# Tail of the layer-0 latent attention: the last head pair's value products per query tile, and the place of the last modulation-projection item

A Trainium2 kernel in raw Bass, reviewed for correctness before it was run.

## The reference

~~~python
import math
import jax, jax.numpy as jnp
from jax import lax
import numpy as np
D_MODEL = 1024
BATCH = 1
SEQ = 128
DEPTH = 2
DEC_BATCH = 1
DEC_SEQ = 512
PAST_LEN = 128
GRID_W = 64
Q_BLOCK = 128
EPS = 1e-6
ROPE_THETA = 10000.0
N_MLA = (DEPTH + 1) // 2
N_GQA = DEPTH // 2
MLA_HEADS = 16
MLA_NOPE = 64
MLA_ROPE = 32
MLA_V = 64
Q_LORA = 384
KV_LORA = 256
KV_DIM = KV_LORA + MLA_ROPE
MLA_SCALE = 1.0 / math.sqrt(MLA_NOPE + MLA_ROPE)
GQA_HEADS = 16
GQA_KV_HEADS = 4
GQA_GROUP = GQA_HEADS // GQA_KV_HEADS
GQA_HEAD_DIM = 64
GQA_SCALE = 1.0 / math.sqrt(GQA_HEAD_DIM)
N_GROUPS = 4
EXPERTS_PER_GROUP = 4
N_EXPERTS = N_GROUPS * EXPERTS_PER_GROUP
TOP_K = 2
EXPERT_FF = 256
kernel_name = "hybrid_mla_gqa_hmoe_diffusion_step"
def rms_norm(x, g):
    xf = x.astype(jnp.float32)
    y = xf * lax.rsqrt(jnp.mean(xf * xf, axis=-1, keepdims=True) + EPS)
    return (y * g.astype(jnp.float32)).astype(x.dtype)
def modulate(h, shift, scale):
    return h * (1 + scale[:, None, :]) + shift[:, None, :]
def axial_rope_tables(n_tokens, rot_dim, dtype):
    rows = n_tokens // GRID_W
    t = jnp.arange(rows * GRID_W)
    row = (t // GRID_W).astype(jnp.float32)
    col = (t % GRID_W).astype(jnp.float32)
    axis_dim = rot_dim // 2
    inv = jnp.power(ROPE_THETA, -jnp.arange(0, axis_dim, 2, dtype=jnp.float32) / axis_dim)
    ang = jnp.concatenate([row[:, None] * inv, col[:, None] * inv], axis=-1)
    return jnp.cos(ang).astype(dtype), jnp.sin(ang).astype(dtype)
def apply_rope(x, cos, sin):
    xp = x.reshape(x.shape[:-1] + (x.shape[-1] // 2, 2))
    x0, x1 = xp[..., 0], xp[..., 1]
    c = cos[None, :, None, :]
    s = sin[None, :, None, :]
    return jnp.stack([x0 * c - x1 * s, x0 * s + x1 * c], axis=-1).reshape(x.shape)
def block_attention(q, k, v, scale):
    B, Tq = q.shape[:2]
    nb = Tq // Q_BLOCK
    qb = q.reshape((B, nb, Q_BLOCK) + q.shape[2:]).swapaxes(0, 1)
    def one_block(qblk):
        s = jnp.einsum('bqhgd,bkhd->bhgqk', qblk, k).astype(jnp.float32) * scale
        p = jax.nn.softmax(s, axis=-1).astype(v.dtype)
        return jnp.einsum('bhgqk,bkhe->bqhge', p, v)
    out = lax.map(one_block, qb)
    return out.swapaxes(0, 1).reshape((B, Tq) + out.shape[3:])
def mla_project(h, w_dq, g_q, w_uq, w_dkv, g_kv):
    B, T, _ = h.shape
    q = (rms_norm(h @ w_dq, g_q) @ w_uq).reshape(B, T, MLA_HEADS, MLA_NOPE + MLA_ROPE)
    kv = h @ w_dkv
    c_kv = rms_norm(kv[..., :KV_LORA], g_kv)
    return q[..., :MLA_NOPE], q[..., MLA_NOPE:], c_kv, kv[..., KV_LORA:]
def mla_attend(q_nope, q_pe, keys, w_uk, w_uv, w_o):
    B, T = q_nope.shape[:2]
    q_lat = jnp.einsum('bthn,chn->bthc', q_nope, w_uk)
    q = jnp.concatenate([q_lat, q_pe], axis=-1)[:, :, None]
    k = keys[:, :, None, :]
    v = keys[:, :, None, :KV_LORA]
    o = block_attention(q, k, v, MLA_SCALE)[:, :, 0]
    o = jnp.einsum('bthc,chv->bthv', o, w_uv).reshape(B, T, MLA_HEADS * MLA_V)
    return o @ w_o
def gqa_project(h, w_qkv, g_q, g_k):
    B, T, _ = h.shape
    qkv = h @ w_qkv
    nq = GQA_HEADS * GQA_HEAD_DIM
    nk = GQA_KV_HEADS * GQA_HEAD_DIM
    q = rms_norm(qkv[..., :nq].reshape(B, T, GQA_HEADS, GQA_HEAD_DIM), g_q)
    k = rms_norm(qkv[..., nq:nq + nk].reshape(B, T, GQA_KV_HEADS, GQA_HEAD_DIM), g_k)
    v = qkv[..., nq + nk:].reshape(B, T, GQA_KV_HEADS, GQA_HEAD_DIM)
    return q, k, v
def gqa_attend(q, k, v, w_o):
    B, T = q.shape[:2]
    qg = q.reshape(B, T, GQA_KV_HEADS, GQA_GROUP, GQA_HEAD_DIM)
    o = block_attention(qg, k, v, GQA_SCALE).reshape(B, T, GQA_HEADS * GQA_HEAD_DIM)
    return o @ w_o
def hier_moe(h, w_group, b_group, w_exp, b_exp, w_gate, w_up, w_down):
    B, T, D = h.shape
    xt = h.reshape(B * T, D)
    N = xt.shape[0]
    g_prob = jax.nn.softmax((xt @ w_group).astype(jnp.float32) + b_group.astype(jnp.float32), axis=-1)
    g_w, g_idx = lax.top_k(g_prob, 1)
    e_logits = ((xt @ w_exp).astype(jnp.float32) + b_exp.astype(jnp.float32)).reshape(N, N_GROUPS, EXPERTS_PER_GROUP)
    idx = jnp.broadcast_to(g_idx[:, :, None], (N, 1, EXPERTS_PER_GROUP))
    e_in = jnp.take_along_axis(e_logits, idx, axis=1)[:, 0]
    e_val, e_idx = lax.top_k(e_in, TOP_K)
    e_w = jax.nn.softmax(e_val, axis=-1) * g_w
    expert_id = g_idx * EXPERTS_PER_GROUP + e_idx
    combine = jnp.sum(jax.nn.one_hot(expert_id, N_EXPERTS, dtype=jnp.float32) * e_w[..., None], axis=1)
    hid = jax.nn.silu(jnp.einsum('nd,edf->nef', xt, w_gate)) * jnp.einsum('nd,edf->nef', xt, w_up)
    hid = hid * combine[:, :, None].astype(hid.dtype)
    out = jnp.einsum('nef,efd->nd', hid, w_down)
    return out.reshape(B, T, D)
def setup_inputs(seed: int = 0) -> dict:
    key = jax.random.key(seed)
    ks = iter(jax.random.split(key, 40))
    f32 = jnp.float32
    D = D_MODEL
    def nrm(shape, scale):
        return scale * jax.random.normal(next(ks), shape, f32)
    def gain(shape):
        return 1.0 + 0.05 * jax.random.normal(next(ks), shape, f32)
    return {
        "x_prompt": nrm((BATCH, SEQ, D), 1.0),
        "x_sample": nrm((DEC_BATCH, DEC_SEQ, D), 1.0),
        "cache_mla": nrm((DEC_BATCH, N_MLA, PAST_LEN, KV_DIM), 1.0),
        "cache_gqa": nrm((DEC_BATCH, N_GQA, PAST_LEN, 2, GQA_KV_HEADS, GQA_HEAD_DIM), 1.0),
        "c": nrm((DEC_BATCH, D), 1.0),
        "c_ctx": nrm((D,), 1.0),
        "ada_w": nrm((DEPTH, D, 6 * D), 0.5 * D ** -0.5),
        "ada_b": nrm((DEPTH, 6 * D), 0.01),
        "norm_mix": gain((DEPTH, D)),
        "norm_ffn": gain((DEPTH, D)),
        "mla_w_dq": nrm((N_MLA, D, Q_LORA), D ** -0.5),
        "mla_q_norm": gain((N_MLA, Q_LORA)),
        "mla_w_uq": nrm((N_MLA, Q_LORA, MLA_HEADS * (MLA_NOPE + MLA_ROPE)), Q_LORA ** -0.5),
        "mla_w_dkv": nrm((N_MLA, D, KV_DIM), D ** -0.5),
        "mla_kv_norm": gain((N_MLA, KV_LORA)),
        "mla_w_uk": nrm((N_MLA, KV_LORA, MLA_HEADS, MLA_NOPE), KV_LORA ** -0.5),
        "mla_w_uv": nrm((N_MLA, KV_LORA, MLA_HEADS, MLA_V), KV_LORA ** -0.5),
        "mla_w_o": nrm((N_MLA, MLA_HEADS * MLA_V, D), (MLA_HEADS * MLA_V) ** -0.5),
        "gqa_w_qkv": nrm((N_GQA, D, (GQA_HEADS + 2 * GQA_KV_HEADS) * GQA_HEAD_DIM), D ** -0.5),
        "gqa_q_norm": gain((N_GQA, GQA_HEAD_DIM)),
        "gqa_k_norm": gain((N_GQA, GQA_HEAD_DIM)),
        "gqa_w_o": nrm((N_GQA, GQA_HEADS * GQA_HEAD_DIM, D), (GQA_HEADS * GQA_HEAD_DIM) ** -0.5),
        "moe_w_group": nrm((DEPTH, D, N_GROUPS), D ** -0.5),
        "moe_b_group": nrm((DEPTH, N_GROUPS), 0.01),
        "moe_w_expert": nrm((DEPTH, D, N_EXPERTS), D ** -0.5),
        "moe_b_expert": nrm((DEPTH, N_EXPERTS), 0.01),
        "moe_w_gate": nrm((DEPTH, N_EXPERTS, D, EXPERT_FF), D ** -0.5),
        "moe_w_up": nrm((DEPTH, N_EXPERTS, D, EXPERT_FF), D ** -0.5),
        "moe_w_down": nrm((DEPTH, N_EXPERTS, EXPERT_FF, D), EXPERT_FF ** -0.5),
        "final_norm": gain((D,)),
    }
def reference(x_prompt, x_sample, cache_mla, cache_gqa, c, c_ctx,
              ada_w, ada_b, norm_mix, norm_ffn,
              mla_w_dq, mla_q_norm, mla_w_uq, mla_w_dkv, mla_kv_norm, mla_w_uk, mla_w_uv, mla_w_o,
              gqa_w_qkv, gqa_q_norm, gqa_k_norm, gqa_w_o,
              moe_w_group, moe_b_group, moe_w_expert, moe_b_expert, moe_w_gate, moe_w_up, moe_w_down,
              final_norm):
    n_lat = x_sample.shape[1]
    cos_mla, sin_mla = axial_rope_tables(n_lat, MLA_ROPE, x_sample.dtype)
    cos_gqa, sin_gqa = axial_rope_tables(n_lat, GQA_HEAD_DIM, x_sample.dtype)
    xp, xs = x_prompt, x_sample
    mla_states, gqa_states = [], []
    for l in range(DEPTH):
        j = l // 2
        mod_p = (jax.nn.silu(c_ctx) @ ada_w[l] + ada_b[l])[None]
        mod_s = jax.nn.silu(c) @ ada_w[l] + ada_b[l]
        sh_a_p, sc_a_p, gt_a_p, sh_m_p, sc_m_p, gt_m_p = jnp.split(mod_p, 6, axis=-1)
        sh_a_s, sc_a_s, gt_a_s, sh_m_s, sc_m_s, gt_m_s = jnp.split(mod_s, 6, axis=-1)
        hp = modulate(rms_norm(xp, norm_mix[l]), sh_a_p, sc_a_p)
        hs = modulate(rms_norm(xs, norm_mix[l]), sh_a_s, sc_a_s)
        if l % 2 == 0:
            prm = (mla_w_dq[j], mla_q_norm[j], mla_w_uq[j], mla_w_dkv[j], mla_kv_norm[j])
            qn_p, qpe_p, ckv_p, kpe_p = mla_project(hp, *prm)
            keys_p = jnp.concatenate([ckv_p, kpe_p], axis=-1)
            mix_p = mla_attend(qn_p, qpe_p, keys_p, mla_w_uk[j], mla_w_uv[j], mla_w_o[j])
            mla_states.append(keys_p)
            qn_s, qpe_s, ckv_s, kpe_s = mla_project(hs, *prm)
            qpe_s = apply_rope(qpe_s, cos_mla, sin_mla)
            kpe_s = apply_rope(kpe_s[:, :, None], cos_mla, sin_mla)[:, :, 0]
            keys_s = jnp.concatenate([cache_mla[:, j], jnp.concatenate([ckv_s, kpe_s], axis=-1)], axis=1)
            mix_s = mla_attend(qn_s, qpe_s, keys_s, mla_w_uk[j], mla_w_uv[j], mla_w_o[j])
        else:
            q_p, k_p, v_p = gqa_project(hp, gqa_w_qkv[j], gqa_q_norm[j], gqa_k_norm[j])
            mix_p = gqa_attend(q_p, k_p, v_p, gqa_w_o[j])
            gqa_states.append(jnp.stack([k_p, v_p], axis=2))
            q_s, k_s, v_s = gqa_project(hs, gqa_w_qkv[j], gqa_q_norm[j], gqa_k_norm[j])
            q_s = apply_rope(q_s, cos_gqa, sin_gqa)
            k_s = apply_rope(k_s, cos_gqa, sin_gqa)
            k_all = jnp.concatenate([cache_gqa[:, j, :, 0], k_s], axis=1)
            v_all = jnp.concatenate([cache_gqa[:, j, :, 1], v_s], axis=1)
            mix_s = gqa_attend(q_s, k_all, v_all, gqa_w_o[j])
        xp = xp + gt_a_p[:, None, :] * mix_p
        xs = xs + gt_a_s[:, None, :] * mix_s
        moe_prm = (moe_w_group[l], moe_b_group[l], moe_w_expert[l], moe_b_expert[l],
                   moe_w_gate[l], moe_w_up[l], moe_w_down[l])
        hp = modulate(rms_norm(xp, norm_ffn[l]), sh_m_p, sc_m_p)
        hs = modulate(rms_norm(xs, norm_ffn[l]), sh_m_s, sc_m_s)
        xp = xp + gt_m_p[:, None, :] * hier_moe(hp, *moe_prm)
        xs = xs + gt_m_s[:, None, :] * hier_moe(hs, *moe_prm)
    y_prompt = rms_norm(xp, final_norm)
    y_sample = rms_norm(xs, final_norm)
    new_mla = jnp.stack(mla_states, axis=1)
    new_gqa = jnp.stack(gqa_states, axis=1)
    return (y_prompt, y_sample, new_mla, new_gqa)
_drawn_inputs = setup_inputs
def setup_inputs(seed=0):
    import zlib
    import numpy as np
    out = dict(_drawn_inputs(seed))
    spreads = {}
    factors = {'cache_mla': 4.451,
     'cache_gqa': 5.08,
     'ada_b': 3.662,
     'mla_q_norm': 8.0,
     'gqa_q_norm': 8.0,
     'moe_b_group': 5.744,
     'moe_b_expert': 8.0}
    for name, (base, spread) in spreads.items():
        noise = np.random.default_rng([zlib.crc32(name.encode()), seed]).standard_normal(out[name].shape)
        drawn = base * np.exp(spread * noise) if base else spread * noise
        out[name] = __import__('jax').numpy.asarray(drawn.astype(out[name].dtype))
    for name, factor in factors.items():
        out[name] = (out[name] * factor).astype(out[name].dtype)
    return out
~~~

## The kernel before

This version passed the check below.

Parts that the change does not touch are left out, as marked.

~~~python
from contextlib import ExitStack
import numpy as np
import concourse.bass as bass
from concourse import mybir
F32 = mybir.dt.float32
I32 = mybir.dt.int32
ALU = mybir.AluOpType
ACT = mybir.ActivationFunctionType
AX = mybir.AxisListType
ds = bass.ds
P = 128
D = 1024
KD = D // P
NTILE = 5
LAT = NTILE - 1
NKEYT = 6
KEYS = NKEYT * P
LKEYS = 5 * P
EPS = 1e-6
HEADS = 16
PAIR = HEADS // 2
NOPE, ROPE, VD = 64, 32, 64
QD = NOPE + ROPE
QL, KVL = 384, 256
KV = KVL + ROPE
KVH, HD = 4, 64
HALF_HEADS = HEADS // 2
NG, EPG = 4, 4
NE = NG * EPG
NR = NG + NE
FF = 256
TOK = NTILE * P
PAIRS = 2 * TOK
SLOT_TILES = (PAIRS - NE) // P + NE
OVER = SLOT_TILES - NE
CAP = TOK
SPARE_ROW = NE * CAP
ROWS = SPARE_ROW + P
GRID_W = 64
BANK = 512
SLOT = 4096
NSLOT = 4
HALF_SLOT = SLOT // 2
PER_PAIR = 2 * NTILE
STEPS = PAIR * PER_PAIR
NB = LKEYS // P
QW = 2 * P
GROUPS = PAIR * NTILE
CTX_AT = 4
UNITS_AT = ((0, 5, 0, 3), (0, 6, 3, NB), (1, 7, 0, 3), (1, 8, 3, NB))
LAST_GROUP = GROUPS + 4
ADA_G = 4
ADA_Q = P // ADA_G
AW = 384
ADA_START = 6
UKV_BEFORE = 13
BUSY_START = (8, 4, 6, 8, 0, 0)
ADA_ITEMS = [(0, a, min(AW, 2 * D - a)) for a in range(0, 2 * D, AW)] + [(0, a, min(AW, 6 * D - a)) for a in range(2 * D, 6 * D, AW)]
ADA_0 = len(ADA_ITEMS)
ADA_ITEMS += [(1, a, AW) for a in range(0, 6 * D, AW)]
ADA_ALL = len(ADA_ITEMS)
ADA_OFF = [D * sum(w for _, _, w in ADA_ITEMS[:j]) for j in range(ADA_ALL + 1)]
ADA_PART = {(0, 1): ADA_0, (1, 0): ADA_0 + 6, (1, 1): ADA_ALL}
ADA_FROM = (ADA_START, 8, 10, 12, 15, ADA_0)
ADA_SLOT = (0, 1, 2, 3, 5, 6, 4, 0, 1, 2, 3, 4, 0, 1, 2, 0, 1)
PART_ROWS = ((0, 2 * KD), (2 * KD, 6 * KD))
KCH, QCH = KEYS // 2, TOK // 2
MAKES = ("k", "k", "q", "q", "q", "q")
MAKE_AT = (0, 1, 3, 6, 7, 8)
ADA_AT = (2, 9)
PROMPT_AT = 4
Q_TURN_AT = (0, NTILE + 1)
LATENTS_AT = ((2, 0, NB),)
NQ, NK = HEADS * HD, KVH * HD
SCALE = (QD ** -0.5, HD ** -0.5)
RING_N = 3
ROUNDS = (SLOT_TILES - RING_N - 1) // RING_N
LOOPED = RING_N * ROUNDS
MASKED = -3.0e38
GATHERS = ((0, 0), (1, 0), (2, 0), (0, 1), (3, 0), (1, 1), (2, 1), (4, 0), (3, 1), (4, 1))
GATHERS_EARLY = 3
C_ID, C_PS, C_EPS, C_ONE = 0, P, P + 2, P + 4
C_TRI, C_CM = C_ONE + P, C_ONE + 2 * P
C_SM = C_CM + LAT * ROPE
C_CG = C_SM + LAT * ROPE
C_SG = C_CG + LAT * HD
C_CQ = C_SG + LAT * HD
C_R4 = C_CQ + TOK
FED, FIXED = 2, 3
PIECE = 1024
C_TT = C_R4 + NG
C_RND = C_TT + SLOT_TILES
C_OV = C_RND + ROUNDS
C_SEL = C_OV + NTILE
C_EB = C_SEL + NR
C_EA = C_EB + NE
C_GS = C_EA + NE
C_GE = C_GS + NE
C_MOD = C_GE + NE
C_T2 = C_MOD + NE // RING_N
C_MORE = C_T2 + 2 * 4 * FIXED
C_IO = C_MORE + 2
C_END = C_IO + FED * P
MODC = 4 * KD
STATS = {"mix0": 0, "ffn0": 1, "mix1": 2, "ffn1": 3, "end": 4}
VB_COND, VB_QN, VB_BIAS, VB_GAIN, VB_END = 0, 16, 19, 35, 43
# ... lines 107 to 112 left out
XB = 32
XQ = P // XB
RING = NSLOT * SLOT
ARENA = RING + 27904
G_KEYS = LKEYS // 2 + P
ZEROINGS = (ROWS + KD * P - 1) // (KD * P)
R_SH = 0
R_EX = R_SH + NTILE * (NG + 1)
R_W = R_EX + NTILE * (NG + 1)
R_M = R_W + 2 * NTILE
R_BEF = R_M + NTILE * NE
R_PL = R_BEF + NTILE * NE
R_FREE = R_PL + 2 * NTILE
RWC = 32
def program(nc, ctx, A, O):
    def sb(name, cols, dt=F32):
        return ctx.enter_context(nc.sbuf_tensor(name, [P, cols], dt))
# ... lines 130 to 132 left out
    def S(name, layer=None):
        key = name if layer is None else f"{name}_{layer}"
        if key not in sems:
            sems[key] = ctx.enter_context(nc.semaphore(key))
        return sems[key]
    const = sb("const", C_END)
    X = sb("X", NTILE * D)
# ... lines 140 to 156 left out
    ps = ctx.enter_context(nc.psum_tensor("ps", [P, 8 * BANK], F32))
    slots = nc.dram_tensor("slot_rows", (ROWS, D), F32).ap()
    modraw = [nc.dram_tensor(f"mod_raw{l}", (ADA_G, 2, 6 * D), F32).ap() for l in range(2)]
    modrow = [nc.dram_tensor(f"mod_rows{l}", (2, 6, D), F32).ap() for l in range(2)]
# ... lines 161 to 184 left out
    def qk_cols(t, a, b):
        return g_last[:, a * HD:b * HD] if t == LAT else g_qk[:, (t % 2) * (NQ + NK) + a * HD:(t % 2) * (NQ + NK) + b * HD]
    def last_query(batch, half, odd):
        n = HEADS // 2
        b = (7, 5)[batch]
        return (split(g_qT[half * HD:(half + 1) * HD], HEADS)[:, batch * n + odd:(batch + 1) * n:2, LAT * P:NTILE * P],
                split(ps[odd * HD:(odd + 1) * HD, b * BANK:(b + 1) * BANK], n // 2))
    def qk_work(t, i, a, b):
        if t == LAT and a >= HEADS:
# ... lines 194 to 198 left out
    M_PT, M_PP = (ar(18560, NB * BANK), ring(10240, NB * BANK)), ring(12800, 2 * P)
    W_PT = ((ar(18944, NB * QW), ar(18944 + NB * QW, NB * QW)), (ring(12288, NB * QW), ring(12288 + NB * QW, NB * QW)))
    W_PP = ring(12288 + 2 * NB * QW, 2 * P)
    G_P = (ar(17664, LKEYS), ar(17664 + LKEYS, LKEYS), ring(15104, LKEYS), ring(15104 + LKEYS, LKEYS))
    oT = (ar(21120, PAIR * TOK), ar(21504, PAIR * TOK))
    mod_raw = (ar(26624, AW), ar(26624 + AW, AW))
    modg, zeros = ar(27392, ADA_G * P), ar(25216, D)
# ... lines 206 to 221 left out
    def step(s):
        m, r = divmod(s, PER_PAIR)
        it, odd = divmod(r, 2)
        return m, it, 2 * m + odd, P if it == 0 else LKEYS
    def pbuf(l, s, n):
# ... lines 227 to 242 left out
    CTX, HALF = 1, (2, 3)
# ... lines 244 to 290 left out
    LANDS = {"gu": 64, "dn": 32}
# ... lines 292 to 328 left out
    def _(sp):
# ... lines 330 to 374 left out
        def experts(l):
            if l == 0:
                sp.wait_ge(S("pv_done"), PV0)
            load_gu(l, 0)
            if l:
                sp.wait_ge(S("qk_ready"), NTILE + 2)
                rows_e_in(1)
                sp.wait_ge(S("pv_done"), wide_done(PAIR - 1, HALF[1]))
            load_gu(l, 1)
            sp.wait_ge(S("mixed"), NTILE * (l + 1))
# ... lines 385 to 394 left out
            for e in range(NE - RING_N):
                end = end_of(e)
                sp.wait_ge(S("gu_done", l), end)
                load_gu(l, e + RING_N)
                if e:
                    end = end_of(e - 1)
                    sp.wait_ge(S("y_done", l), end)
                    load_dn(l, e + RING_N - 1)
            end = end_of(NE - RING_N - 1)
            sp.wait_ge(S("y_done", l), end)
            load_dn(l, NE - 1)
            if l == 0:
# ... lines 407 to 424 left out
        load(S("uq_landed"), w_uq, A["mla_w_uq"], 3)
        for j in range(ADA_0, ADA_ALL):
            load_ada(j)
            if j == ADA_0 + 1:
                mod_fetch(0, 1)
            if j == ADA_0 + 3:
                mod_store(0)
        sp.wait_ge(S("ada_made"), 1 + max(j for j in range(ADA_ALL) if ada_slot_of(j) == 2))
        load(S("wo_landed", 0), w_wo0, A["mla_w_o"][0], KD)
        sp.wait_ge(S("made"), len(MAKES) * PAIR)
        load(S("wo_landed", 0), w_wo1, A["mla_w_o"][1], KD)
        rows_e_in(0)
        sp.wait_ge(S("ada_made"), ADA_ALL)
        experts(0)
        for b in range(3):
            name = (f"qkv{b}", 1, 0)
            if b < 2:
                end = end_of(NE - RING_N + b)
                sp.wait_ge(S("gu_done", 0), end)
            if b:
                sp.wait_ge(*gathered(0, 0, 1))
# ... lines 446 to 499 left out
    def _(act):
# ... lines 501 to 511 left out
        def root(t, bias=eps):
            act.activation(st[:, t:t + 1], ssq[:, t:t + 1], ACT.Sqrt, scale=1.0 / D, bias=bias).then_inc(S("rooted"), 1)
        def mod_out(j):
            act.wait_ge(S("ada_made"), j + 1)
            if 2 <= j < ADA_START + 2:
# ... lines 517 to 532 left out
            a, b = PART_ROWS[part]
            k = b - a
            for v in range(2):
                act.dma_start(split(modg[v * k:(v + 1) * k], ADA_G),
                              modraw[l][:, v, a * P:b * P].rearrange("g (k p) -> k g p", p=P)).then_inc(S("mod_landed"), 16)
                at = (2 * l + v) * 6 * KD
                act.dma_start(mod_vec[v * k:(v + 1) * k, :], A["vec_m"][at + a:at + b]).then_inc(S("mod_landed"), 16)
        def rows_in(dst, l, c, v, sem):
            act.dma_start(dst, modrow[l][v, c:c + 1, :].broadcast_to([P, D])).then_inc(sem, 16)
        def exp(l, s):
            keys, b = step(s)[3], s % HEADS
            act.wait_ge(S("max_ready"), l * STEPS + s + 1)
            act.activation(split(pbuf(l, s, keys), 2 if keys > P else 1), scores(s, keys), ACT.Exp, bias=hst[:, b:b + 1],
                           accum_out=hsum[:, b:b + 1]).then_inc(S("exp_ready"), 1)
        def heads(hook):
            for s in range(STEPS + 2):
                if s >= 2:
                    j = s - 2
                    m, it, _, keys = step(j)
                    act.wait_ge(S("p_turned"), j + 1)
                    if m:
                        act.wait_ge(S("pv_done"), latent_done(m - 1) if it else prompt_done(m - 1))
                    turned = ps[:, 4 * BANK:4 * BANK + keys]
                    act.activation(pt_out_m(j), split(turned, NB) if it else turned, ACT.Copy).then_inc(S("pt_ready"), 1)
                if s < STEPS:
                    exp(0, s)
                    hook(0, *divmod(s, PER_PAIR))
        def heads_g(hook):
            for p in range(GROUPS + 1):
                for s in (2 * p, 2 * p + 1) if p < GROUPS else ():
                    exp(1, s)
                    hook(1, *divmod(s, PER_PAIR))
                for j in (2 * p - 2, 2 * p - 1) if p else ():
                    m, it, _, keys = step(j)
                    act.wait_ge(S("p_turned"), STEPS + j + 1)
                    if m:
                        act.wait_ge(S("pv_done"), wide_done(m - 1, HALF[(it - 1) // 2] if it else CTX))
                    turned = ps[:, turned_at(j):turned_at(j) + keys]
                    act.activation(pt_out_g(j), split(turned, NB) if it else turned, ACT.Copy).then_inc(S("pt_ready"), 1)
                if p in Q_TURN_AT:
                    batch = Q_TURN_AT.index(p)
                    act.wait_ge(S("turned", 1), NKEYT + 1 + batch)
                    for half in range(2):
                        out, in_ = last_query(batch, half, 0)
                        act.activation(out, in_, ACT.Copy, scale=SCALE[1]).then_inc(S("last_queries"), 1)
        def late_columns(l):
            act.wait_ge(S("n_turned"), NTILE * l + 1)
            for k in range(KD // 2, KD):
                at = MODC * l + k
                last = act.activation(hT[l](0)[:, k * P:(k + 1) * P], ps[:, k * P:(k + 1) * P], ACT.Identity,
                                      scale=modc[:, at + KD:at + KD + 1], bias=modc[:, at:at + 1])
            last.then_inc(S("cond_ready"), 1)
        def key_out(m, c):
            act.wait_ge(S("made"), len(MAKES) * m + c + 1)
            at = (2 * m % 4) * KEYS + c * KCH
            act.activation(m_kT[0:NOPE, at:at + KCH], bank(7, KCH)[0:NOPE], ACT.Copy).then_inc(S("made_even"), 1)
        def hook(l, m, r):
            if l == 0 and m + 1 < PAIR and r < 2:
                key_out(m + 1, r)
            for j, at in zip(ada_in(l, m), ADA_AT):
                if r == at:
                    mod_out(j)
        def experts(l):
            def hT_out(t):
                if t >= 2:
                    act.wait_ge(S("logits_part"), NTILE * l + t - 1)
                hT = e_hT[:, (t % 2) * D:(t % 2 + 1) * D]
                if t == LAT:
                    act.wait_ge(S("half_turned"), l + 1)
                    act.activation(hT[:, 0:BANK], bank(0), ACT.Copy).then_inc(S("half_hT"), 1)
                    act.wait_ge(S("h_turned"), NTILE * l + t + 1)
                    act.activation(hT[:, BANK:D], bank(1), ACT.Copy).then_inc(S("hT_out"), 1)
                else:
                    act.wait_ge(S("h_turned"), NTILE * l + t + 1)
                    act.activation(hT, ps[:, 0:D], ACT.Copy).then_inc(S("hT_out"), 1)
            def parts_out(t):
                act.wait_ge(S("logits_part"), NTILE * l + t + 1)
                act.activation(e_LT, bank(2, P), ACT.Copy).then_inc(S("parts_out"), 1)
            act.wait_ge(S("pv_done"), wide_done(PAIR - 1, HALF[1]) if l else PV0)
            act.wait_ge(S("mod_stored"), 32 * (l + 1))
            for v in range(2):
                rows_in(gate_a[:, v * D:(v + 1) * D], l, 2, v, S("gates_a"))
            if l == 0:
                mod_fetch(1, 0)
            for t in range(NTILE + 2):
                if 2 <= t:
                    parts_out(t - 2)
                if 1 <= t <= NTILE:
# ... lines 621 to 671 left out
            R = rounds_needed(act, l)
# ... lines 673 to 694 left out
        for j in range(ADA_START):
            mod_out(j)
        act.wait_ge(S("cols_ready"), 2)
        late_columns(0)
# ... lines 699 to 711 left out
        for t in range(NTILE):
# ... lines 713 to 724 left out
            for j in ada_between(t):
                mod_out(j)
        turned_m(NTILE - 1)
        act.wait_ge(S("state_stored"), 16)
# ... lines 729 to 816 left out
    def _(dve):
# ... lines 818 to 877 left out
        def prompt_out(l, m):
            dve.wait_ge(S("pv_done"), wide_done(m, CTX) if l else prompt_done(m))
            nc.vector.tensor_copy(oT_block(l, m, 0), bank(7, P)).then_inc(S("oT_prompt"), 1)
        def latent_out(m):
            dve.wait_ge(S("pv_done"), latent_done(m))
            nc.vector.tensor_copy(oT_block(0, m, 1, LAT), bank(6)).then_inc(S("oT_latent"), 1)
        def half_out(m, half):
            dve.wait_ge(S("pv_done"), wide_done(m, HALF[half]))
            nc.vector.tensor_copy(oT_block(1, m, 1 + 2 * half, 2), half_bank(half)).then_inc(S("oT_latent"), 1)
        def peak(l, s):
            b = s % HEADS
            dve.wait_ge(S("scored"), l * STEPS + s + 1)
            nc.vector.tensor_reduce(hst[:, b:b + 1], scores(s, step(s)[3]), AX.XY, ALU.max, negate=True)\
                .then_inc(S("max_ready"), 1)
        def normalize(l, j):
            b, keys = j % HEADS, step(j)[3]
            dve.wait_ge(S("exp_ready"), l * STEPS + j + 1)
            nc.vector.reciprocal(hinv[:, b:b + 1], hsum[:, b:b + 1])
            settle()
# ... lines 897 to 988 left out
        W = NQ + NK
        ALL_HEADS = HEADS + KVH
# ... lines 991 to 1074 left out
        T_LG, T_SC, T_M, T_MX, T_O = (R_FREE + k for k in (0, NR, 2 * NR, 2 * NR + G5, 2 * NR + 2 * G5))
# ... lines 1076 to 1079 left out
        T_END = T_D + NG
# ... lines 1081 to 1090 left out
        def pick(l, t):
# ... lines 1092 to 1100 left out
            M = rt(R_M + t * NE, NE)
# ... lines 1102 to 1198 left out
        def experts(l):
# ... lines 1200 to 1260 left out
            R = rounds_needed(dve, l)
# ... lines 1262 to 1303 left out
        def final(t):
            row_stats("end", t, t + 1)
            b = sum_bank(t)
            nc.vector.scalar_tensor_tensor(y_rows[:, t * D:(t + 1) * D], ps[:, b * BANK:(b + 2) * BANK], rstd[:, t:t + 1], norm_row, ALU.mult, ALU.mult)\
# ... lines 1308 to 1343 left out
    def _(pe):
        mm = nc.tensor.matmul
        def turn(out, in_, rows=P):
            return nc.tensor.transpose(out, in_, ident[0:rows, 0:rows])
        def keep_busy(n, b):
            for _ in range(n):
                mm(bank(b, P), ident, ident, start=True, stop=True)
        pe.wait_ge(S("first_inputs"), 16 * len(first_inputs))
        turn(bank(4, VB_END), vecb[0:VB_END], VB_END).then_inc(S("cols_turned"), 1)
        def ada(j):
            c = cond[:].rearrange("p (v k) -> p k v", v=2)
            pe.wait_ge(*ada_landed(j))
# ... lines 1356 to 1358 left out
            for r in range(KD // ADA_G):
                for g in range(ADA_G):
                    k = ADA_G * r + g
                    last = mm(ada_bank(j)[ADA_Q * g:ADA_Q * g + 2, :], c[:, k], w[:, k], start=r == 0, stop=r == KD // ADA_G - 1)
            last.then_inc(S("ada_made"), 1)
        def turn_mods(l):
# ... lines 1365 to 1373 left out
        def project(l, t, parts, out_sem):
# ... lines 1375 to 1380 left out
            for n, b in enumerate((2, 0, 1) if keys_first else range(len(parts))):
# ... lines 1382 to 1391 left out
                for k in range(KD):
                    if keys_first and n == 2 and k == KD - 1:
                        turn_keys_g(LAT)
                    last = mm(bank(2 + b, cols), hT[l](t)[:, k * P:(k + 1) * P], w[:, k], start=k == 0, stop=k == KD - 1)
                if keys_first and n < 2:
                    last.then_inc(S("last_keys"), 1)
            last.then_inc(S("projected"), 1)
        def mix(l, it, part):
            if it == 0 and part == 0:
                pe.wait_ge(S("wo_landed", l), 64)
                pe.wait_ge(S("oT_latent"), PAIR + l * 2 * PAIR)
                pe.wait_ge(S("oT_prompt"), (l + 1) * PAIR)
                pe.wait_ge(S("pt_ready"), (l + 1) * STEPS)
            if it >= 2 and part == 0:
                pe.wait_ge(S("mix_out"), l * NTILE + it - 1)
            half, ks = part // 2, range(KD // 2 * (part % 2), KD // 2 * (part % 2 + 1))
            w = split((w_wo0, w_wo1)[half], KD)
            for k in ks:
                last = mm(bank(mix_bank(it) + half), oT_block(l, k, it), w[:, k], start=k == 0, stop=k == KD - 1)
            if part == 1 and it == LAT:
                last.then_inc(S("half_mixed"), 1)
            if part == 3:
                last.then_inc(S("mixed"), 1)
        def spare_free(m, r):
            more = m + 1 < PAIR
            pe.wait_ge(S("made_out"), len(MAKES) * (m + 1) + sum(at < r for at in MAKE_AT) if more else len(MAKES) * PAIR)
            pe.wait_ge(S("made_even"), 2 * (m + 1) + sum(at < r for at in MAKE_AT[0:2]) if more else 2 * PAIR)
            pe.wait_ge(S("ada_out"), ADA_0 + 2 * m + sum(at < r for at in ADA_AT))
            if m + (r > PROMPT_AT):
                pe.wait_ge(S("oT_prompt"), m + (r > PROMPT_AT))
        def heads(score, v_of, hook):
            def prompt(m):
                pe.wait_ge(S("pt_ready"), m * PER_PAIR + 2)
                spare_free(m, PROMPT_AT)
                for odd in range(2):
                    last = mm(bank(7, P)[VD * odd:VD * (odd + 1)], v_of(2 * m + odd, NKEYT - 1), M_PP[:, odd * P:(odd + 1) * P],
                              start=True, stop=True)
                last.then_inc(S("pv_done"), 1)
            def latents(m, first, end):
                if first == 0:
                    pe.wait_ge(S("pt_ready"), (m + 1) * PER_PAIR)
                    if m:
                        pe.wait_ge(S("oT_latent"), m)
                for j in range(first, end):
                    for odd in range(2):
                        last = mm(bank(6)[VD * odd:VD * (odd + 1)], v_of(2 * m + odd, j), M_PT[odd][:, j * BANK:(j + 1) * BANK],
                                  start=j == 0, stop=j == NB - 1)
                if end == NB:
                    last.then_inc(S("pv_done"), 1)
            for s in range(STEPS + 4):
                if s < STEPS:
                    if s >= 2:
                        pe.wait_ge(S("exp_ready"), s - 1)
                    score(s).then_inc(S("scored"), 1)
                if 0 <= s - 2 < STEPS:
                    j = s - 2
                    keys = step(j)[3]
                    pe.wait_ge(S("p_ready"), j + 1)
                    if j:
                        pe.wait_ge(S("pt_ready"), j)
                    for k in range(keys // P):
                        last = turn(ps[:, 4 * BANK + k * P:4 * BANK + (k + 1) * P], pbuf(0, j, keys)[:, k * P:(k + 1) * P])
                    last.then_inc(S("p_turned"), 1)
                if s < STEPS:
                    hook(*divmod(s, PER_PAIR))
                m, r = divmod(s, PER_PAIR)
                if m < PAIR and r == PROMPT_AT:
                    prompt(m)
                for at, first, end in LATENTS_AT:
                    if m and r == at:
                        latents(m - 1, first, end)
        def heads_g(score, v_of, last_turns):
            g = STEPS
            def context(m):
                pe.wait_ge(S("pt_ready"), g + m * PER_PAIR + 2)
                if m:
                    pe.wait_ge(S("oT_latent"), PAIR + 2 * m)
                else:
                    pe.wait_ge(S("last_queries"), 4)
                for odd in range(2):
                    last = mm(bank(7, P)[VD * odd:VD * (odd + 1)], v_of(2 * m + odd, NKEYT - 1), W_PP[:, odd * P:(odd + 1) * P],
                              start=True, stop=True)
                last.then_inc(S("pv_done"), 1)
            def units(m, half, first, end):
                if first == 0:
                    pe.wait_ge(S("pt_ready"), g + m * PER_PAIR + 6 + 4 * half)
                    if half:
                        pe.wait_ge(S("oT_latent"), PAIR + 2 * m + 1)
                    else:
                        pe.wait_ge(S("oT_prompt"), PAIR + m + 1)
                for j in range(first, end):
                    for odd in range(2):
                        last = mm(half_bank(half)[VD * odd:VD * (odd + 1)], v_of(2 * m + odd, j),
                                  W_PT[half][odd][:, j * QW:(j + 1) * QW], start=j == 0, stop=j == NB - 1)
                if end == NB:
                    last.then_inc(S("pv_done"), 1)
            def turns(j):
                m, it, _, keys = step(j)
# ... lines 1490 to 1495 left out
                pe.wait_ge(S("p_ready"), g + j + 1)
                for k in range(NB):
                    last = turn(ps[:, turned_at(j) + k * P:turned_at(j) + (k + 1) * P], a[:, k * P:(k + 1) * P])
                pe.wait_ge(S("p_ready"), g + j + 2)
                first = turn(ps[:, turned_at(j + 1):turned_at(j + 1) + P], b[:, 0:P])
                first.then_inc(S("p_turned"), 1)
                for k in range(1, NB):
                    last = turn(ps[:, turned_at(j + 1) + k * P:turned_at(j + 1) + (k + 1) * P], b[:, k * P:(k + 1) * P])
                last.then_inc(S("p_turned"), 1)
            for p in range(LAST_GROUP):
# ... lines 1506 to 1512 left out
                m, r = divmod(p - CTX_AT, NTILE)
                if 0 <= m < PAIR and r == 0:
                    context(m)
                for half, at, first, end in UNITS_AT:
                    m, r = divmod(p - at, NTILE)
                    if 0 <= m < PAIR and r == 0:
                        units(m, half, first, end)
                if 0 < p <= GROUPS:
                    pe.wait_ge(S("pt_ready"), g + 2 * p - 2)
                    if p - 1 == Q_TURN_AT[1]:
                        pe.wait_ge(S("last_queries"), 8)
# ... lines 1524 to 1527 left out
        def sum_parts(j):
            pe.wait_ge(S("ada_out"), j + 1)
            l, at, w = ADA_ITEMS[j]
            for a in range(0, w, P):
                k = (at + a) // P
                last = mm(bank(4, MODC)[:, k::2 * KD], mod_raw[j % 2][:, a:a + P], const[:, C_PS:C_PS + 2], start=True, stop=True)
            last.then_inc(S("mod_summed"), 1)
        for j in range(ADA_START):
            ada(j)
            if j:
                sum_parts(j - 1)
# ... lines 1539 to 1542 left out
        def turn_keys_m(t):
# ... lines 1544 to 1552 left out
            turn(ps[0:ROPE, 5 * BANK + 2 * P:5 * BANK + 3 * P], key[:, KVL:KV]).then_inc(S("turned", 0), 1)
        def turn_queries_g(t, at, first=0, end=HEADS // 2):
            for m in range(first, end):
                last = turn(ps[:, at * BANK + (m - first) * P:at * BANK + (m - first + 1) * P], qk_cols(t, 2 * m, 2 * m + 2))
            return last
        def turn_keys_g(t):
# ... lines 1559 to 1570 left out
        def projection(l, parts, turn_keys, out_sem):
# ... lines 1572 to 1582 left out
            for t in range(NTILE):
# ... lines 1584 to 1586 left out
                if l == 0:
                    for j in ada_between(t):
                        ada(j)
            if l == 0:
                turn_keys(NTILE - 1)
# ... lines 1592 to 1595 left out
        def make(m, i):
            if MAKES[i] == "k":
                w = split(w_uk, 2)
                for k in range(2):
                    last = mm(bank(7, KCH), w[:, k, m * P:(m + 1) * P], m_ckvT[:, k * KEYS + i * KCH:k * KEYS + (i + 1) * KCH],
                              start=k == 0, stop=k == 1)
            else:
                h, c = 2 * m + (i - 2) // 2, (i - 2) % 2
                w = split(w_uq, 3)
                for k in range(3):
                    at = k * TOK + c * QCH
                    last = mm(bank(7, QCH), w[:, k, h * P:(h + 1) * P], m_qlT[:, at:at + QCH], start=k == 0, stop=k == 2)
            last.then_inc(S("made"), 1)
        def values(j):
# ... lines 1610 to 1612 left out
            for n in range(2):
                for k in range(2):
                    last = mm(bank(2 * (j % 2) + n), m_ckvT[:, k * KEYS + j * P:k * KEYS + (j + 1) * P],
                              w[:, k, n * BANK:(n + 1) * BANK], start=k == 0, stop=k == 1)
            last.then_inc(S("v_made"), 1)
        for i in range(len(MAKES)):
            if i == 1:
                pe.wait_ge(S("turned_out", 0), NKEYT)
            if i == MAKES.index("q"):
                pe.wait_ge(S("uq_landed"), 32)
            if i:
                pe.wait_ge(S("made_out"), i)
                pe.wait_ge(S("made_even"), min(i, 2))
            make(0, i)
            values(i)
        def score_m(s):
            m, it, h, keys = step(s)
            if s == 0:
                pe.wait_ge(S("v_even"), NKEYT // 2)
                pe.wait_ge(S("v_odd"), NKEYT // 2)
            if s % PER_PAIR == 0:
                pe.wait_ge(S("made_out"), len(MAKES) * (m + 1))
                pe.wait_ge(S("made_even"), 2 * (m + 1))
            first, w = (5 * P, P) if keys == P else (0, keys // 2)
            at = (h % 4) * TOK + it * P
            for c in range(keys // w):
                k = (h % 4) * KEYS + first + c * w
                last = mm(scores(s, keys)[:, c], m_qT[:, at:at + P], m_kT[:, k:k + w], start=True, stop=True)
            return last
        def hook(m, r):
            if m + 1 < PAIR and r in MAKE_AT:
                spare_free(m, r)
                make(m + 1, MAKE_AT.index(r))
            for j, at in zip(ada_in(0, m), ADA_AT):
                if r == at:
                    spare_free(m, r)
                    ada(j)
        heads(score_m, lambda h, j: m_V[:, j * D + h * VD:j * D + (h + 1) * VD], hook)
        def experts(l):
            def turn_h(t):
                pe.wait_ge(*(S("half_h"), l + 1) if t == LAT else (S("h_ready"), NTILE * l + t + 1))
                if t:
                    pe.wait_ge(S("hT_out"), NTILE * l + t)
                for k in range(KD):
                    if t == LAT and k == KD // 2:
                        last.then_inc(S("half_turned"), 1)
                        pe.wait_ge(S("h_ready"), NTILE * l + NTILE)
                    last = turn(ps[:, k * P:(k + 1) * P], e_h[:, t * D + k * P:t * D + (k + 1) * P])
                last.then_inc(S("h_turned"), 1)
            def logits_part(t):
                pe.wait_ge(*(S("half_hT"), l + 1) if t == LAT else (S("hT_out"), NTILE * l + t + 1))
                if t:
                    pe.wait_ge(S("logits_in"), NTILE * l + t)
                for r in range(KD // ADA_G):
                    if t == LAT and r:
                        pe.wait_ge(S("hT_out"), NTILE * l + NTILE)
                    for g in range(ADA_G):
                        k = ADA_G * r + g
                        last = mm(bank(2, P)[RWC * g:RWC * (g + 1)], rw[:, k * RWC:(k + 1) * RWC],
                                  e_hT[:, (t % 2) * D + k * P:(t % 2) * D + (k + 1) * P], start=r == 0, stop=r == KD // ADA_G - 1)
                last.then_inc(S("logits_part"), 1)
            def logits(t):
                pe.wait_ge(S("parts_out"), NTILE * l + t + 1)
                mm(bank(2, NR, P), e_LT, const[:, C_SEL:C_SEL + NR], start=True, stop=True).then_inc(S("logits"), 1)
            def rank(t):
                pe.wait_ge(S("picked"), NTILE * l + t + 1)
                M, before = e_r[:, R_M + t * NE:R_M + (t + 1) * NE], e_r[:, R_BEF + t * NE:R_BEF + (t + 1) * NE]
                last = mm(bank(3, NE, t * NE), tri, M, start=True, stop=t == 0)
                if t:
                    last = mm(bank(3, NE, t * NE), ones, before, start=False, stop=True)
                last.then_inc(S("ranked"), 1)
                if t == NTILE - 1:
                    mm(bank(0, NE), ones, before, start=True, stop=False)
                    mm(bank(0, NE), ones, M, start=False, stop=True).then_inc(S("counted"), 1)
            def feed_first(t, half):
                if t == 0:
# ... lines 1689 to 1691 left out
                for k in range(half * KD // 2, (half + 1) * KD // 2):
                    last = mm(ps[:, 4 * BANK + k * n:4 * BANK + (k + 1) * n], e_h[:, t * D + k:(t + 1) * D:KD], e_first[t],
                              start=t == 0 and k * n % BANK == 0, stop=t == NTILE - 1 and (k + 1) * n % BANK == 0)
                if t == NTILE - 1:
# ... lines 1696 to 1734 left out
            def gate_up(t, u, w, ahead, between=None):
                pe.wait_ge(S("xsT_ready", l), t + 1)
                d = None
                for k in range(KD):
# ... lines 1739 to 1744 left out
                    if ahead is not None and k == 4:
                        d = (d, needed(ahead))
                    last = mm(bank(gu_bank(u)), e_xsT[:, nth(u, D)][:, k * P:(k + 1) * P], w(k * BANK, BANK),
                              start=k == 0, stop=k == KD - 1)
                last.then_inc(S("gu_done", l), 1)
                return d
            def dynamic(at, n):
                return lambda first, cols: arena[:, ds(at, n)][:, first:first + cols]
            def next_weights(t):
                w, of = weights_at(gu_at, t, 3 * SLOT), needed(t)
                pe.wait_ge(S("gu_ready"), of)
                return dynamic(w, SLOT)
            def turn_hid(t, u):
# ... lines 1758 to 1760 left out
                last.then_inc(S("hid_turned", l), 1)
            def planned_down(t, u, plan_of, end=False):
                at, of = plan_of
                pe.wait_ge(S("dn_ready"), of)
                down(t, u, dynamic(at, HALF_SLOT), end)
            def down(t, u, w, end=False):
                pe.wait_ge(S("hidT_ready", l), t + 1)
                pe.wait_ge(S("y_out", l), t + 1)
                for n in range(2):
                    for k in range(2):
                        last = mm(bank(6 + n), e_hidT[:, nth(u, FF)][:, k * P:(k + 1) * P],
                                  w(k * D + n * BANK, BANK), start=k == 0, stop=k == 1)
                    if n == 0 and end:
                        last.then_inc(S("half_y"), 1)
                last.then_inc(S("y_done", l), 1)
            def static(name):
                wait_landed(pe, name)
                slot = slot_of(name)
                return lambda first, cols: slot[:, first:first + cols]
            gate_up(0, 0, static(("gu", l, 0)), None)
            pe.wait_ge(S("first_half"), FED * (l + 1))
# ... lines 1782 to 1784 left out
            R = rounds_needed(pe, l)
# ... lines 1786 to 1817 left out
        def last_sums():
            def part(t, rows, first, end=False):
                for n in range(2):
                    last = mm(bank(sum_bank(t) + n), ident, rows[:, n * BANK:(n + 1) * BANK], start=first, stop=end)
# ... lines 1822 to 1834 left out
        def last_turns(batch):
            pe.wait_ge(S("qk_ready"), NTILE + 1 + batch)
            if batch:
                pe.wait_ge(S("pt_ready"), STEPS + PER_PAIR)
            turn_queries_g(LAT, (7, 5)[batch], 4 * batch, 4 * batch + 4).then_inc(S("turned", 1), 1)
        heads_g(score_g, lambda h, j: g_V[:, j * NK + (h // 4) * HD:j * NK + (h // 4 + 1) * HD], last_turns)
# ... lines 1841 to 1887 left out
def kernel(**inputs):
# ... lines 1889 to 1921 left out
    A = {n: nc.dram_tensor(f"in_{n}", x.shape, mybir.dt.from_np(x.dtype), kind="ExternalInput").ap() for n, x in lay.items()}
    shapes = ((1, P, D), (1, LAT * P, D), (1, 1, P, KV), (1, 1, P, 2, KVH, HD))
    O = [nc.dram_tensor(f"out_{i}", s, F32, kind="ExternalOutput").ap() for i, s in enumerate(shapes)]
# ... lines 1925 to 1929 left out
~~~

## The change

The last head pair of layer 0 used to run its latent value product as one block after every softmax tile had been transposed. The change splits that block into one product per 128-query tile, issued as soon as the tile's transposed probabilities are ready, so that only one tile's work remains after the last softmax step. The last `ada` item of layer 1 moves from step 79 to step 81, into the time PE spends waiting for the final tile. ACT evacuates that item after its last probability copy, so the copy is no longer delayed by it.

~~~diff
--- before.py
+++ after.py
@@ -69,9 +69,10 @@
 MAKE_AT = (0, 1, 3, 6, 7, 8)
 ADA_AT = (2, 9)
 PROMPT_AT = 4
 Q_TURN_AT = (0, NTILE + 1)
-LATENTS_AT = ((2, 0, NB),)
+LATENTS_AT = 2
+LAST_ADA = STEPS + 1
 NQ, NK = HEADS * HD, KVH * HD
 SCALE = (QD ** -0.5, HD ** -0.5)
 RING_N = 3
 ROUNDS = (SLOT_TILES - RING_N - 1) // RING_N
@@ -556,8 +557,10 @@
                     act.activation(pt_out_m(j), split(turned, NB) if it else turned, ACT.Copy).then_inc(S("pt_ready"), 1)
                 if s < STEPS:
                     exp(0, s)
                     hook(0, *divmod(s, PER_PAIR))
+                if s == LAST_ADA:
+                    mod_out(ADA_ALL - 1)
         def heads_g(hook):
             for p in range(GROUPS + 1):
                 for s in (2 * p, 2 * p + 1) if p < GROUPS else ():
                     exp(1, s)
@@ -589,9 +592,9 @@
         def hook(l, m, r):
             if l == 0 and m + 1 < PAIR and r < 2:
                 key_out(m + 1, r)
             for j, at in zip(ada_in(l, m), ADA_AT):
-                if r == at:
+                if r == at and j < ADA_ALL - 1:
                     mod_out(j)
         def experts(l):
             def hT_out(t):
                 if t >= 2:
@@ -1426,18 +1429,28 @@
                 for odd in range(2):
                     last = mm(bank(7, P)[VD * odd:VD * (odd + 1)], v_of(2 * m + odd, NKEYT - 1), M_PP[:, odd * P:(odd + 1) * P],
                               start=True, stop=True)
                 last.then_inc(S("pv_done"), 1)
-            def latents(m, first, end):
-                if first == 0:
-                    pe.wait_ge(S("pt_ready"), (m + 1) * PER_PAIR)
-                    if m:
-                        pe.wait_ge(S("oT_latent"), m)
-                for j in range(first, end):
+            def latents(m):
+                pe.wait_ge(S("pt_ready"), (m + 1) * PER_PAIR)
+                if m:
+                    pe.wait_ge(S("oT_latent"), m)
+                for j in range(NB):
                     for odd in range(2):
                         last = mm(bank(6)[VD * odd:VD * (odd + 1)], v_of(2 * m + odd, j), M_PT[odd][:, j * BANK:(j + 1) * BANK],
                                   start=j == 0, stop=j == NB - 1)
-                if end == NB:
+                last.then_inc(S("pv_done"), 1)
+            def last_latents(it):
+                m = PAIR - 1
+                pe.wait_ge(S("pt_ready"), m * PER_PAIR + 2 * it + 2)
+                if it == 1:
+                    pe.wait_ge(S("oT_latent"), m)
+                for j in range(NB):
+                    for odd in range(2):
+                        at = j * BANK + (it - 1) * P
+                        last = mm(bank(6, P, (it - 1) * P)[VD * odd:VD * (odd + 1)], v_of(2 * m + odd, j), M_PT[odd][:, at:at + P],
+                                  start=j == 0, stop=j == NB - 1)
+                if it == LAT:
                     last.then_inc(S("pv_done"), 1)
             for s in range(STEPS + 4):
                 if s < STEPS:
                     if s >= 2:
@@ -1456,11 +1469,15 @@
                     hook(*divmod(s, PER_PAIR))
                 m, r = divmod(s, PER_PAIR)
                 if m < PAIR and r == PROMPT_AT:
                     prompt(m)
-                for at, first, end in LATENTS_AT:
-                    if m and r == at:
-                        latents(m - 1, first, end)
+                if 0 < m < PAIR and r == LATENTS_AT:
+                    latents(m - 1)
+                if s % 2 == 0 and s >= (PAIR - 1) * PER_PAIR + 6:
+                    last_latents((s - 4 - (PAIR - 1) * PER_PAIR) // 2)
+                if s == LAST_ADA:
+                    spare_free(PAIR - 1, ADA_AT[1])
+                    ada(ADA_ALL - 1)
         def heads_g(score, v_of, last_turns):
             g = STEPS
             def context(m):
                 pe.wait_ge(S("pt_ready"), g + m * PER_PAIR + 2)
@@ -1643,9 +1660,9 @@
             if m + 1 < PAIR and r in MAKE_AT:
                 spare_free(m, r)
                 make(m + 1, MAKE_AT.index(r))
             for j, at in zip(ada_in(0, m), ADA_AT):
-                if r == at:
+                if r == at and j < ADA_ALL - 1:
                     spare_free(m, r)
                     ada(j)
         heads(score_m, lambda h, j: m_V[:, j * D + h * VD:j * D + (h + 1) * VD], hook)
         def experts(l):
~~~

## The check

The check is the build for the chip, then a run in the instruction-level simulator with its race detector on. The run must end, and the outputs must be finite and agree with the reference within bounds. The ways it can end:

A. it passes
B. a data race: two accesses to the same memory (SBUF, PSUM or DRAM) that nothing orders, a PSUM bank conflict among them
C. a semaphore race: a wait that different increments can meet, or an increment or clear that is not ordered with a wait and can change what the wait sees
D. deadlock or hang: instructions wait on each other for ever, whether the build finds the cycle, the simulator stops, or the run times out
E. NaN or inf turns up in an output or on the way
F. wrong values: finite, but they differ from the reference by more than the check allows
G. a read of memory that was never written or still holds another tile's data, or an access out of bounds
H. the build refuses the kernel: no space, an operand or instruction that the hardware rules do not allow, or a check of the builder such as low-precision accumulation
I. the chip stops the program with an error

## The review, before the run

The constants are `PAIR` = 8, `PER_PAIR` = 10, `STEPS` = 80, `NB` = 5, `ADA_0` = 17, `ADA_ALL` = 33 and `LAST_ADA` = 81.

**Trips of `last_latents`.** The guard `s % 2 == 0 and s >= 76` fires at s = 76, 78, 80 and 82, and `(s - 74) // 2` gives it = 1, 2, 3, 4. `0 < m < PAIR` keeps `latents(m - 1)` for pairs 0 to 6 and drops the old call at s = 82. No tile is lost or doubled.

**`pt_ready`.** The waits are 74, 76, 78 and 80. Tile `it` is steps 70+2it and 71+2it, so 72+2it copies are exactly enough. At s = 82 ACT can have done copy 79, because PE turned step 79 at s = 81.

**`pv_done`.** Only it == `LAT` increments. The order stays latents(6), prompt(7), then the last latents, and the total stays 16.

**Bank 6.** The it = 1 product waits `oT_latent` >= 7, so DVE has read pair 6. The four groups run one after another in disjoint 128-column ranges, and the two heads sit in different quadrants. The Trainium skill's PSUM page says that a starting matmul clears written bits over the bank and its quadrants but leaves data alone. Finished tiles therefore survive the next `start`. DVE reads the bank only after all 512 columns are written.

**Indices.** `j * BANK + (it - 1) * P` stays within `NB * BANK`. It picks the same columns that the wide product used for that tile.

**Possible hang at s = 76.** PE now needs `latent_out(6)` six steps earlier than before. By then PE has issued latents(6) at s = 72 and score(76). DVE blocks only if its unshown loop places `latent_out` after step r = 6. That is unlikely for a product issued at r = 2.

**Last `ada`, counts.** Item 32 is skipped in both hooks and called once on each engine. `spare_free(7, 9)` waits `ada_out` >= 17 + 14 + 1 = 32 and `oT_prompt` >= 8; both are reachable. ACT's loop ends at s = 81, so `mod_out(32)` does run. ACT sends copy 79 first, and PE issues `ada(32)` without needing anything further from ACT. SP's `ada_made` >= 33 is met later and holds back no load that PE needs before s = 81.

**Bank 7 after the loop (least trusted).** `spare_free` guards the bank shared by `make`, `prompt` and `ada`. Its waits, with `bank(7, ...)` in `make` and `prompt`, put `ada(32)` in bank 7. ACT reads it in `mod_out(32)`.

The next user should be `mix(0, ...)`, writing `bank(mix_bank(it) + half)`. The routing work that overlaps it takes banks 0–1 (`turn_h`), 2 (`logits_part`, `logits`) and 3 (`rank`). The double-buffered two-bank `mix` is left with banks 4–7. Tile 0 or tile 1 therefore writes bank 7, and only `it >= 2` waits `mix_out`.

The waits before `mix` are `wo_landed`, `oT_latent` 8, `oT_prompt` 8 and `pt_ready` 80.

- Before the change, ACT ran `mod_out(32)` at s = 79, ahead of copies 78 and 79. `pt_ready` >= 80 therefore implied that bank 7 had been read.
- After the change, `mod_out(32)` follows the copy that makes `pt_ready` 80. None of the four waits covers it.
- `oT_latent` 8 comes from DVE after PE's last product, and that product waits for nothing of ACT later than `pt_ready` 80.
- `wo_landed` depends on SP, which waits `ada_made` and `made`, not `ada_out`.

No shown line makes PE wait `ada_out` >= 33 before `mix`. ACT's read and PE's write of bank 7 are then unordered. The real-time gap is comfortable, so values would probably be right, but a race detector that follows semaphores would report it. The skill's PSUM page also treats a TensorE write and a ScalarE read of one bank and quadrant as a collision. Only a wait in unshown code, or a `mix_bank` that avoids bank 7, would close this.

**Other reuse.** Ring loads for the experts still follow `ada_made` 33 and `pv_done` 16. The accumulation order per output element is unchanged, so the numerics are too.

Chances: A 0.29, B 0.57, C 0.02, D 0.06, E 0.01, F 0.02, G 0.01, H 0.01, I 0.01.

Forecast: B

## The result

The version failed with a data race.

~~~text
PsumBankConflict: PSUM bank conflict (core 0): PE WRITE(ps) and the earlier Activation READ(ps) both use PSUM bank 7, partitions 0-31, and nothing orders them: the earlier instruction is Activation instruction #333 and engine PE is only synchronized with Activation instructions through #332. Two engines may not access one 2048-byte PSUM bank within the same 32-partition quadrant at the same time, reads included and whether or not their bytes overlap (here partitions 0-127 on Activation and 0-127 on PE): the bank is one single-ported RAM per partition and the hardware does not arbitrate. On trn2 the NEFF runs to completion and NRT reports TRAINIUM_NC_ERROR_TYPE_PSUM_COLLISION (NRT_EXEC_COMPLETED_WITH_ERR, code 1004), a colliding read can return corrupted data and a colliding Activation or DVE write is mostly dropped; measured for every pairing of a PE write, an Activation read or write and a DVE read or write in one block, clean across quadrants and across banks. Order the two with a semaphore wait, or put them on different banks. (neuron-cc's scheduler fences such pairs, in a pass concourse does not run; Tile serializes the accesses to each PSUM bank.)
Prior Instruction I-1963 : ACT Activation wait:S[mod_raw_out0]>=416 out=[dt.float32@arena_set+43008:[[44288, 128], [1, 384]]] in=[dt.float32@ps_set+3584:[[4096, 128], [1, 384]], 0, 1, 0] func=ActivationFunctionType.Copy  update:S[ada_out]++1
Current Instruction I-7803 :  PE Matmult out=[dt.float32@ps_set+3584:[[4096, 128], [1, 512]]] in=[dt.float32@arena_set+4096:[[44288, 128], [1, 512]], dt.float32@arena_set+37504:[[44288, 128], [1, 128]]] start_tensor_calc=True stop_tensor_calc=False tile_size=(128, 128) tile_position=(0, 0) 
~~~

## The repair

A later version passed the same check. Against the failing version:

~~~diff
--- before.py
+++ after.py
@@ -1401,18 +1401,20 @@
             last.then_inc(S("projected"), 1)
         def mix(l, it, part):
             if it == 0 and part == 0:
                 pe.wait_ge(S("wo_landed", l), 64)
                 pe.wait_ge(S("oT_latent"), PAIR + l * 2 * PAIR)
                 pe.wait_ge(S("oT_prompt"), (l + 1) * PAIR)
                 pe.wait_ge(S("pt_ready"), (l + 1) * STEPS)
             if it >= 2 and part == 0:
                 pe.wait_ge(S("mix_out"), l * NTILE + it - 1)
+            if l == 0 and it == 0 and part == 2:
+                pe.wait_ge(S("ada_out"), ADA_ALL)
             half, ks = part // 2, range(KD // 2 * (part % 2), KD // 2 * (part % 2 + 1))
             w = split((w_wo0, w_wo1)[half], KD)
             for k in ks:
                 last = mm(bank(mix_bank(it) + half), oT_block(l, k, it), w[:, k], start=k == 0, stop=k == KD - 1)
             if part == 1 and it == LAT:
                 last.then_inc(S("half_mixed"), 1)
             if part == 3:
                 last.then_inc(S("mixed"), 1)
         def spare_free(m, r):
~~~

## Why

The two instructions in the message can be placed from printed code.

**The reader.** The ACT instruction reads PSUM from element 3584 = 7 × 512, bank 7, 384 columns wide. It writes `arena_set+43008` and increments `ada_out`. `RING` is 4 × 4096 = 16384, and `mod_raw[0]` is `ar(26624, AW)`; 16384 + 26624 = 43008. So this is the copy inside `mod_out` for an even item. `mod_out(ADA_ALL - 1)`, item 32, is even, and it is the item the change moved.

**The writer.** The PE matmul writes all 512 columns of bank 7 with start set and stop clear. Its stationary operand is at 37504 = 16384 + 21120, the first column of `oT[0]`. `mix` writes `bank(mix_bank(it) + half)`. With eight banks and two halves, bank 7 must be half 1 with `mix_bank` 6. `start=k == 0` with half 1 is the first matmul of part 2. The first column of `oT[0]` fits tile 0, and the repair names the same place.

**What ordered them before.** ACT ran `mod_out(32)` from `hook` at step 79. Copies 78 and 79 followed at s = 80 and 81. The opening waits of `mix` include `pe.wait_ge(S("pt_ready"), (l + 1) * STEPS)`, which is 80 for layer 0. ACT reaches 80 only at copy 79, so passing that wait implied that bank 7 had been read. No line said so; the order of the ACT program did.

**What the change did.** `LAST_ADA` is 81. At s = 81 ACT first issues copy 79, which makes `pt_ready` 80, and then `mod_out(ADA_ALL - 1)`. The read now follows the increment PE waits for. This agrees with the message: the read is Activation instruction #333, and PE is synchronized "only … through #332".

The other waits in front of `mix` do not cover the read. `oT_latent` and `oT_prompt` are DVE increments. The printed SP waits around `wo_landed` are on `ada_made` and `made`, which PE increments. `spare_free(PAIR - 1, ADA_AT[1])` waits `ada_out` >= 17 + 14 + 1 = 32, one short of item 32. It has to be, because it runs before item 32 is made.

**The repair.** Two lines do all of it:

`if l == 0 and it == 0 and part == 2:`
`pe.wait_ge(S("ada_out"), ADA_ALL)`

`ADA_ALL` is 33. The 33rd `ada_out` increment sits on the reading ACT instruction itself, as the message shows, so PE cannot write bank 7 before that read has completed. This is a true ordering, not a way to quiet the check. Parts 0 and 1 write bank 6 and may still run during the read, which is why the wait stands at part 2. Later writes to bank 7 follow in PE's own order. The wait cannot hang on PE: `ada(32)` is issued at s = 81, ahead of `mix`. The repaired version passed.

The rest of the change is unaltered in the repaired version: the per-tile `last_latents`, its bank 6 columns and the moved item. The per-tile products are not the fault, and the new place of the item needed only the added wait.

**Not settled.** The evidence does not show how close in time the read and the write came, or whether the numbers would have been wrong. The bodies of `mod_out` and `mix_bank` are left out; their banks come from the message's addresses.

## On a chip

Yes, if the two meet in time: the Trainium skill's PSUM page says a TensorE write and a ScalarE read in one bank and quadrant raise a collision error that ends with status 1004, and that the colliding read can return wrong data. A read that came wholly after the write would take `mix` sums as modulation data, which follows from the code. How often this would happen is not shown: parts 0 and 1 of `mix` come before the write, but the ACT read also waits on `mod_raw_out0` and could be held back.

## The review in hindsight

The forecast and the cause were both right: bank 7, `mod_out(32)` as reader, the layer-0 `mix` as writer. The deciding step was placing the two ACT instructions at s = 81 against the wait in `mix`: "`mod_out(32)` follows the copy that makes `pt_ready` 80. None of the four waits covers it." Asking what the old position had implied exposed an order that no wait stated. Deriving bank 7 from the banks used by `turn_h`, `logits_part` and `rank` stood in for the missing `mix_bank`, and the run confirmed it.

One remark went further than its support: "The real-time gap is comfortable, so values would probably be right". No timing was worked out, and the message shows that the ACT read itself waits for `mod_raw_out0` >= 416, so the read can be held back by more than PE's progress. The letter did not depend on it.

## What to carry to other kernels

When an instruction moves later in its engine's program, list every increment it used to precede and now follows. Any other engine that waits for one of those increments may have relied on the old order without naming the buffer. For each PSUM bank and 32-partition quadrant the moved instruction reads, find the next access by another engine and require a wait on an increment that the read itself makes on completion, or on one that is ordered after that completion; an increment on a trailing `nop` with no wait or drain in between is not. A wait one count short, such as `ada_out` 32 for the 33rd item, does not order that item.
